# A change to a kernel

A Trainium2 kernel in raw Bass. Each change is traced through the code before it is run; then its result is given, and at the end why.

## The inputs

From the reference program:

~~~python
D_MODEL = 1024
BATCH = 1
SEQ = 1024
DEPTH = 2
GRID_W = 64
CTX_LEN = 256
ROPE_BASE = 10000.0
A_HEADS = 4
A_DQK = D_MODEL // (8 * A_HEADS)
A_DV = 2 * A_DQK
A_WIDTH = A_HEADS * A_DV
A_QK = A_HEADS * 2 * A_DQK
Q_BLOCK = 128
B_HEADS = 4
B_DK = D_MODEL // (4 * B_HEADS)
B_DV = D_MODEL // (4 * B_HEADS)
B_WIDTH = B_HEADS * B_DV
B_QK = B_HEADS * B_DK
RET_CHUNK = 128
RET_LOG_GAMMA = tuple(math.log(1.0 - 2.0 ** (-5 - h)) for h in range(B_HEADS))
C_GROUPS = 4
C_WIDTH = D_MODEL // 4
C_GW = C_WIDTH // C_GROUPS
POOL_WINDOWS = (2, 4, 8, 16)
D_WIDTH = D_MODEL // 4
CONV_K = 31
MIX_WIDTH = A_WIDTH + B_WIDTH + C_WIDTH + D_WIDTH
D_FF = ((8 * D_MODEL + 3 * 256 - 1) // (3 * 256)) * 256
COL_SIZES = (A_QK, A_WIDTH, B_QK, B_WIDTH, A_QK, B_QK, B_WIDTH, B_WIDTH, C_WIDTH, 2 * D_WIDTH)
CTX_COLS = A_QK + A_WIDTH + B_QK + B_WIDTH
IN_COLS = sum(COL_SIZES)
kernel_name = 'hybrid_diffusion_parallel_groups'
_drawn_inputs = setup_inputs
def setup_inputs(seed: int = 0) -> dict:
    key = jax.random.key(seed)
    ks = jax.random.split(key, 28)
    L, D = DEPTH, D_MODEL
    def nrm(k, shape, s):
        return jax.random.normal(k, shape, jnp.float32) * s
    def gain(k, shape):
        return 1.0 + 0.1 * jax.random.normal(k, shape, jnp.float32)
    return {
        'x': nrm(ks[0], (BATCH, SEQ, D), 1.0),
        'c': nrm(ks[1], (BATCH, D), 1.0),
        'ctx': nrm(ks[2], (BATCH, CTX_LEN, D), 1.0),
        'c_ctx': nrm(ks[3], (D,), 1.0),
        'w_ada': nrm(ks[4], (L, D, 6 * D), 0.5 * D ** -0.5),
        'b_ada': nrm(ks[5], (L, 6 * D), 0.02),
        'g_pre_mix': gain(ks[6], (L, D)),
        'g_post_mix': gain(ks[7], (L, D)),
        'g_pre_ffn': gain(ks[8], (L, D)),
        'g_post_ffn': gain(ks[9], (L, D)),
        'w_in': nrm(ks[10], (L, D, IN_COLS), D ** -0.5),
        'w_out': nrm(ks[11], (L, MIX_WIDTH, D), MIX_WIDTH ** -0.5),
        'lam_q1': nrm(ks[12], (L, A_DQK), 0.1),
        'lam_k1': nrm(ks[13], (L, A_DQK), 0.1),
        'lam_q2': nrm(ks[14], (L, A_DQK), 0.1),
        'lam_k2': nrm(ks[15], (L, A_DQK), 0.1),
        'g_subln': gain(ks[16], (L, A_DV)),
        'w_pool': nrm(ks[17], (L, C_GROUPS, C_GW, C_GW), C_GW ** -0.5),
        's_pool': 0.5 + 0.1 * jax.random.normal(ks[18], (L, C_WIDTH), jnp.float32),
        'conv_w': nrm(ks[19], (L, CONV_K, 1, D_WIDTH), CONV_K ** -0.5),
        'conv_b': nrm(ks[20], (L, D_WIDTH), 0.02),
        'conv_ln_g': gain(ks[21], (L, D_WIDTH)),
        'conv_ln_b': nrm(ks[22], (L, D_WIDTH), 0.02),
        'w_conv_out': nrm(ks[23], (L, D_WIDTH, D_WIDTH), D_WIDTH ** -0.5),
        'w_ffn_gate': nrm(ks[24], (L, D, D_FF), D ** -0.5),
        'w_ffn_up': nrm(ks[25], (L, D, D_FF), D ** -0.5),
        'w_ffn_down': nrm(ks[26], (L, D_FF, D), D_FF ** -0.5),
    }
def setup_inputs(seed=0):
    import zlib
    import numpy as np
    out = dict(_drawn_inputs(seed))
    spreads = {}
    factors = {'lam_q1': 26.857,
     'lam_k1': 5.361,
     'lam_q2': 8.0,
     'lam_k2': 200.0,
     'conv_b': 8.0,
     'conv_ln_g': 2.724,
     'conv_ln_b': 35.899,
     'g_subln': 3.816,
     's_pool': 3.522}
    for name, (base, spread) in spreads.items():
        noise = np.random.default_rng([zlib.crc32(name.encode()), seed]).standard_normal(out[name].shape)
        drawn = base * np.exp(spread * noise) if base else spread * noise
        out[name] = jnp.asarray(drawn.astype(out[name].dtype))
    for name, factor in factors.items():
        out[name] = (out[name] * factor).astype(out[name].dtype)
    return out
~~~

## The kernel

This version passes the check below. Parts that the changes do not touch are left out, as marked.

~~~python
import math
from contextlib import ExitStack
import numpy as np
import concourse.bass as bass
from concourse import mybir
ALU = mybir.AluOpType
ACT = mybir.ActivationFunctionType
AX = mybir.AxisListType
F32 = mybir.dt.float32
F16 = mybir.dt.float16
P = 128
D = 1024
KD = D // P
LAYERS = 2
CTX, LAT = 256, 1024
TOK = CTX + LAT
NTILE = TOK // P
CT = CTX // P
DFF = 2816
NF = DFF // P
FPARTS = (8, 6, 8)
NIN = 22
HA, DQ, DV = 4, 32, 64
HB, DK = 4, 64
TAPS, HALF = 31, 15
PADW = HALF + CTX + HALF + LAT + HALF
SEG = ((HALF, 0, CTX), (2 * HALF + CTX, CTX, LAT))
WS, XS = 64.0, 16.0
# ... lines 29 to 35 stand in the diff
SMALLS = {"g_pre": KD * 2, "g_post": KD * 2, "conv_w": 2 * TAPS, "conv_b": 2, "ln_g": 2, "ln_b": 2,
          "s_pool": 2, "g_sub": 1}
SM_AT = {}
_at = 0
# ... lines 40 to 43 left out
def spans(t0, t1=TOK):
    return [(a, min(a + 512, t1)) for a in range(t0, t1, 512)]
def halves(l):
    return ((0, 512), (512, TOK)) if l < LAYERS - 1 else ((CTX, 768), (768, TOK))
# ... lines 48 to 50 left out
        last = l == LAYERS - 1
        for first in (1, 3):
# ... lines 53 to 57 left out
STEPS = norm_steps()
H_STEPS = [s for s in STEPS if s[0] % 2 == 0]
Y_STEPS = [s for s in STEPS if s[0] % 2]
# ... lines 61 to 63 left out
def rows_before(inst, half):
    kind = Y_STEPS if inst % 2 else H_STEPS
    return KD * ([s[0] for s in kind].index(inst) + half)
class Chain:
    def __init__(self, eng, s):
        self.eng, self.s, self.base, self.k = eng, s, 0, 0
    def link(self, ins):
        ins.then_inc(self.s, 1)
        self.k += 1
        self.eng.wait_ge(self.s, self.base + self.k)
# ... lines 74 to 79 left out
def build(nc, a, out):
    with ExitStack() as ctx:
        def sb(name, shape, dt=F32):
            return ctx.enter_context(nc.sbuf_tensor(name, shape, dt))
        def sem(name):
            return ctx.enter_context(nc.semaphore(name))
        R = sb("R", [P, 32, TOK])
        X = sb("X", [P, 4 * PADW])
        stage = sb("stage", [P, 2, KD, P])
        whi = sb("whi", [P, 2, KD, P], F16)
        wlo = sb("wlo", [P, 2, KD, P], F16)
# ... lines 91 to 93 left out
        SW = sb("SW", [P, 768])
        T = sb("T", [P, 1024])
# ... lines 96 to 111 left out
        PS = ctx.enter_context(nc.psum_tensor("PS", [P, 8, 512], F32))
        R16 = R[:, :, :].rearrange("p r t -> p (r t)").bitcast(F16).rearrange("p (r t) -> p r t", r=32)
        PSF = PS[:, :, :].rearrange("p b t -> p (b t)")
        def hl(row, part, c0, c1):
            return R16[:, row, part * TOK + c0:part * TOK + c1]
        def hlr(row, n, part, c0, w):
            return R16[:, row:row + n, bass.ds(part * TOK + c0, w)]
        def slot(s, t0=0, t1=TOK):
# ... lines 120 to 125 left out
        def half_row(row, part, c0, c1, l):
            a0, a1 = next(h for h in halves(l) if h[0] <= c0 < h[1])
            at = 2 * a0 + part * (a1 - a0) - a0
            return R16[:, row, at + c0:at + c1]
# ... lines 130 to 161 left out
        ada_rows = SW[:, 512:640]
        pv_head, o_cols = PS[:, 7, 0:P], PS[:, 7, 256:512]
        headT = SW[:, 0:512].rearrange("p (h c) -> p h c", h=HA)
# ... lines 165 to 170 stand in the diff
            b_tab=32, gate_tanh=4, roped_ps=12, roped=12, d_tab=16,
            states_zero=1, tr_ps=NTILE, v_tok=NTILE, k_tok=NTILE, vw=NTILE, kv_ps=NTILE, state=NTILE - 1, kv_fwd=NTILE - 1,
            state_fwd=NTILE - 1,
# ... lines 174 to 185 stand in the diff
        ring_landed = [sem(f"ring_landed{j}") for j in range(3)]
        S |= {n: sem(n) for n in "scores nbias maxed exps w wt_ps wt pv pv_out".split()}
        X16 = X[:, :].bitcast(F16)
# ... lines 189 to 200 left out
        def stacks(l):
            return [(m, i, j, c0, c1) for m, (i, c0, c1) in enumerate(rotary(l)) for j in range(4)]
        def at(name, l):
            return PER_LAYER[name] * l
# ... lines 205 to 211 stand in the diff
            at = l * LAYER_UNITS
            for name, q, h, n, _ in stages():
                if (name, q, h) == (stage, part, half):
                    return at
                at += n
        def gemm_list():
            out_ = []
            for l in range(LAYERS):
                for _, _, _, n, K in stages():
                    out_ += [K] * n
            return out_
        UK = gemm_list()
# ... lines 224 to 229 stand in the diff
            return sum(t < NTILE - 1 for t in B_ORDER[:i + 1])
        def first_tok(l):
            return CTX if l == LAYERS - 1 else 0
        def segs(l):
            return SEG[1:] if first_tok(l) else SEG
        def ffn_passes(l):
            out_, done = [], 0
# ... lines 237 to 260 left out
        def heads_before(l, run, name):
            total = 0
            for x in range(l + 1):
                for kind, _, nt, nk in attend_runs(x):
                    if (x, kind) == (l, run):
                        return total
                    per = {"scores": 2, "exps": 2, "wt_ps": len(key_groups(nk)), "wt": len(key_groups(nk)),
# ... lines 268 to 281 left out
        ADA_FFN = 3 * KD
# ... lines 283 to 288 left out
        ADA_F0 = ada0(1) - ADA_FFN
# ... lines 290 to 294 left out
        def pairs(eng, n, body, start=0):
            for i in range(2 * start):
                body(i, i, 0)
            if n > 2 * start + 2:
                with eng.Fori(start, n // 2 - 1) as r:
                    for j in range(2):
                        body(2 * r + j, j, r)
            for j in range(2):
                body(n - 2 + j, j, n // 2 - 1)
        @block.sync
        def _(sp):
# ... lines 306 to 310 left out
            for name, dst in (("ident", ident), ("rtab", rtab)):
                sp.dma_start(dst[:, :], a[name]).then_inc(S["consts"], 16)
# ... lines 313 to 316 left out
                             ).then_inc(ada_landed[i % KD], 16)
            def modulation(i, j):
                sp.wait_ge(S["ada_used"], i + (ADA_F0 - 1))
# ... lines 320 to 325 stand in the diff
                    for j in range(2):
                        sp.dma_start(stage[:, j, 0:K, :], src[j]).then_inc(w_landed[j], 16)
                    start = 1
                if start == n // 2:
                    return
                with sp.Fori(start, n // 2) as r:
                    for j in range(2):
                        sp.wait_ge(S["w_lo"], 2 * r + (u0 + j - 1))
                        sp.dma_start(stage[:, j, 0:K, :], src[bass.ds(2 * r + j, 1)].rearrange("a p k m -> p (a k) m")
                                     ).then_inc(w_landed[j], 16)
                        if then:
                            then(r, j)
            for l in range(LAYERS):
# ... lines 339 to 372 left out
                                     ).then_inc(ring_landed[j], 16)
                stream(unit0(l, "out") + 2, KD - 2, KD, a["w_out"][l][2:KD])
                stream(unit0(l, "out", 0, 1), KD, KD, a["w_out"][l])
# ... lines 376 to 383 stand in the diff
                            sp.wait_ge(S["vec_ready"], 2)
                            sp.dma_start(bada[:, 0:ADA_FFN], a["b_ada"][:, ADA_F0:ADA_F0 + ADA_FFN]).then_inc(S["b_ada"], 16)
                            for j in range(2):
                                modulation(j, j)
                            stream(unit0(l, "gu", q, 1) + 2, 2 * nf - 2, KD, gu[2:2 * nf], lambda r, j: modulation(2 * r + (2 + j), j))
                            stream(unit0(l, "down", q), KD, nf, down, lambda r, j: modulation(2 * r + (2 * nf + j), j))
                        else:
# ... lines 391 to 398 stand in the diff
                for d in range(KD):
                    sp.wait_ge(S["h_rows"], rows_before(4 * LAYERS - 1, h) + d + 1)
                    sp.dma_start(out[d][:, a0 - CTX:a1 - CTX], R[:, H + d, a0:a1]).then_inc(S["out_done"], 16)
            sp.wait_ge(S["out_done"], 2 * 16 * KD)
# ... lines 403 to 409 stand in the diff
                def products(k, c0, c1):
                    for q, (w, part) in enumerate(((whi, 0), (whi, 1), (wlo, 0))):
                        row = hl(row0 + k, part, c0, c1) if half_of is None else half_row(row0 + k, part, c0, c1, half_of)
                        last = mm(slot(j, t0, t1)[:, c0 - t0:c1 - t0], w[:, j, k, :], row,
                                  start=(k == 0 and q == 0), stop=(k == K - 1 and q == 2))
                    return last
                if rows_from is None:
                    for c0, c1 in spans(t0, t1):
                        for k in range(K):
# ... lines 419 to 434 stand in the diff
                    pe.wait_ge(S["y_sq_used"], (KD - 1) * (Y_STEPS.index(STEPS[k]) + 1))
                else:
                    pe.wait_ge(S["h_sq_used"], (KD - 1) * (H_STEPS.index(STEPS[k]) + 1))
                for x in range((a1 - a0) // P):
                    last = mm(PS[:, 7, x:x + 1], xrow(0)[:, a0 + x * P:a0 + (x + 1) * P], ones[:, 0:1], start=True, stop=True)
                last.then_inc(S["sumsq"], 1)
            def spread(k):
                inst, a0, a1 = STEPS[k]
                pe.wait_ge(S["diag"], k + 1)
# ... lines 444 to 462 left out
            def ada_final(unit, dst):
                pe.wait_ge(S["ada_rows"], unit + (evacuated(0) + 1))
                mm(dst, ada_rows, pick, start=True, stop=True).then_inc(S["ada_done"], 1)
            def ffn_modulation(i, j, turn):
                if not (isinstance(i, int) and i == 0):
# ... lines 468 to 473 stand in the diff
                NG, keys, done = len(groups), nk * P, tiles_before(l, run)
                def scores(r, h, c, shape=None):
                    n = 4 * r + h
                    if not (isinstance(r, int) and n == 0):
                        pe.wait_ge(s("exps"), 2 * n + (c - 1) + before("exps"))
                    if shape is not None:
                        modulation_end(*shape)
                    if c and NG == 3 and not (isinstance(r, int) and n < 2):
                        pe.wait_ge(s("wt"), NG * n - NG + before("wt"))
# ... lines 483 to 487 left out
                def turn(r, h, p):
                    n = 4 * r + h
                    k0, m = groups[p]
# ... lines 491 to 501 left out
                def values(r, h, p):
                    n = 4 * r + h
                    k0, m = groups[p]
# ... lines 505 to 515 left out
                def modulation(r, h):
                    for i in ada_step(l, run, h):
                        j = i % ADA_SLOTS[l]
                        pe.wait_ge(ring_landed[j], 16 * (l + 1) * r + (LAT // P * 16 * l + 16 * (i // ADA_SLOTS[l] + 1)))
                        ada_part(PS[:, 7, P:2 * P], ring[j])
# ... lines 521 to 594 left out
            for l in range(LAYERS):
# ... lines 596 to 762 left out
                for q, nf, h, a0, a1, done in ffn_passes(l):
                    n = 2 * nf
                    if q == 0 and h == 0:
                        for i in range(n):
                            gemm_unit(unit0(l, "gu") + i, i % 2, KD, U, x0, rows_before(4 * l + 2, 0) if i == 0 else None, x1, l)
# ... lines 768 to 784 stand in the diff
                        norm_hook(i, OUT_SLOTS[0] if l < LAYERS - 1 else LAST_SLOTS, step_of(4 * l + 3, 0))
                pe.wait_ge(S["slot_free"], unit0(l + 1, "in"))
                k = step_of(4 * l + 3, 1)
# ... lines 788 to 793 left out
        def _(act):
            A = nc.scalar.activation
            own = Chain(act, S["act_own"])
            def hi_part(v, j, K):
                act.wait_ge(w_landed[j], 8 * v + (16 - 8 * j))
# ... lines 799 to 808 stand in the diff
                        hi_part(nxt, 1 - j, UK[u0 + 1])
                    act.wait_ge(S["units"], nxt)
                    evac(i, j, r)
                pairs(act, n, body)
            def ada_out(unit, src):
                act.wait_ge(S["ada_used"], unit + 1)
                A(ada_rows, src, ACT.Copy).then_inc(S["ada_rows"], 1)
# ... lines 816 to 829 left out
            def modulated(k, d):
# ... lines 831 to 833 left out
                row = wrow(d)
# ... lines 835 to 851 left out
            def attend(l, run, t_first, nt, nk):
                s, before = (lambda n: S[n]), (lambda n: heads_before(l, run, n))
                groups = key_groups(nk)
                NG, keys, done = len(groups), nk * P, tiles_before(l, run)
# ... lines 856 to 942 left out
            for l in range(LAYERS):
# ... lines 944 to 1063 left out
                for q, nf, h, a0, a1, done in ffn_passes(l):
                    def ffn_evac(i, j, r):
# ... lines 1066 to 1080 left out
                    def down_evac(i, j, r):
                        if q == 0:
                            A(R[:, bass.ds(Y + i, 1), t0:], slot(j, t0), ACT.Copy, scale=UNS).then_inc(S["slot_free"], 1)
                    def with_rows(evac, first):
                        if l or q:
                            return evac
                        def f(i, j, r):
# ... lines 1088 to 1096 stand in the diff
                            u = unit0(l, "down", q, half) + i
                            if u + 1 < len(UK):
                                hi_part(u + 1, 1 - i % 2, UK[u + 1])
                            if half:
                                norm_slot(i, OUT_SLOTS[0] if l < LAYERS - 1 else LAST_SLOTS, k3)
                            act.wait_ge(S["slot_free"], u + 1)
# ... lines 1103 to 1112 left out
        def _(dve):
            TS, TT, STT = nc.vector.tensor_scalar, nc.vector.tensor_tensor, nc.vector.scalar_tensor_tensor
            RED = nc.vector.tensor_reduce
            own = Chain(dve, S["dve_own"])
            def lo_part(v, j, K):
# ... lines 1118 to 1127 stand in the diff
                        lo_part(nxt, 1 - j, UK[u0 + 1])
                    evac(i, j, r)
                pairs(dve, n, body)
            def inverse_root(k):
                inst, a0, a1 = STEPS[k]
                n = (a1 - a0) // P
                dve.wait_ge(S["sumsq"], k + 1)
                TS(per_tok[:, 0, 0:n], PS[:, 7, 0:n], 1.0 / D, 1e-6, ALU.mult, ALU.add).then_inc(S["mean_sq"], 1)
                dve.wait_ge(S["root"], k + 1)
# ... lines 1137 to 1165 left out
            def add_rows(k, row0, rows):
                inst, a0, a1 = STEPS[k]
                l, norm = inst // 4, inst % 4 // 2
                def scale(d):
# ... lines 1170 to 1310 left out
            for l in range(LAYERS):
# ... lines 1312 to 1342 left out
                    def f(i, j, r):
                        for x in range(taps):
                            tap(1, taps * i + (first_tap + x))
# ... lines 1346 to 1460 left out
                def gated(n):
                    tok = slice((n + tq) * P, (n + tq + 1) * P)
                    dve.wait_ge(S["yt_ps"], at("yt_ps", l) + n + 1)
                    gates = R[:, G + 6:G + 10, tok]
                    own.link(TT(gates, PS[:, 3, :].rearrange("p (j t) -> p j t", j=4), gates, ALU.mult))
                    TT(gates[:, 0:2, :], gates[:, 0:2, :], gates[:, 2:4, :], ALU.add).then_inc(S["yb_sum"], 1)
# ... lines 1467 to 1492 left out
                for v in range(A_UNITS):
                    lo_part(u0 + 16 + v + 1, (v + 1) % 2, KD)
                    for m, (i, c0, c1) in enumerate(rotary(l)):
                        if i != v - 1:
                            continue
                        w, row = c1 - c0, arow(i)
# ... lines 1499 to 1525 left out
                for q, nf, h, a0, a1, done in ffn_passes(l):
                    def ffn_evac(i, j, r):
# ... lines 1528 to 1543 left out
                        continue
                    def down_evac(i, j, r):
                        if q:
                            dve.wait_ge(S["units"], i + (unit0(l, "down", q) + 1))
# ... lines 1548 to 1559 stand in the diff
                            u = unit0(l, "down", q, half) + i
# ... lines 1561 to 1566 stand in the diff
                            STT(row, slot(i % 2, b0, b1), UNS, row, ALU.mult, ALU.add).then_inc(S["slot_free"], 1)
                k = step_of(4 * l + 3, 1)
                inverse_root(k)
                add_rows(k, Y, range(KD))
# ... lines 1571 to 1574 left out
        def _(pool):
            TT = nc.gpsimd.tensor_tensor
            own = Chain(pool, S["pool_own"])
            def add_square(k, d):
                inst, a0, a1 = STEPS[k]
                ready, used, n = ("y_sq_ready", "y_sq_used", Y_STEPS.index(STEPS[k])) if inst % 2 else \
# ... lines 1581 to 1587 left out
            def root(k):
# ... lines 1589 to 1607 left out
            for l in range(LAYERS):
                t0 = first_tok(l)
                u0 = unit0(l, "in")
# ... lines 1611 to 1621 left out
                for j in range(2):
                    pool.wait_ge(S["slot_free"], u0 + 3 + j)
                    src = Gpad[:, 2 + j, :]
# ... lines 1625 to 1645 left out
                for run, t_first, nt, nk in attend_runs(l):
                    done = tiles_before(l, run)
                    with pool.Fori(0, nt) as r:
                        pool.wait_ge(S["o_var"], r + (done + 1))
# ... lines 1650 to 1653 left out
                    add_square(k1, d)
                for i in range(KD):
                    norm_slot(i, OUT_SLOTS[l], k1)
# ... lines 1657 to 1662 stand in the diff
                for i in range(KD):
                    norm_slot(i, OUT_SLOTS[0] if l < LAYERS - 1 else LAST_SLOTS, k3)
                    add_square(k, i)
# ... lines 1666 to 1670 left out
def _tables():
    f = np.float32
    tok = np.arange(LAT)
    row, col = (tok // 64).astype(f), (tok % 64).astype(f)
    def rope(d):
        nf = d // 4
        inv = (f(10000.0) ** (-np.arange(nf, dtype=f) / f(nf))).astype(f)
# ... lines 1678 to 1725 left out
    tokens = np.concatenate([i["ctx"][0], i["x"][0]])
# ... lines 1727 to 1736 left out
    for q, nf in enumerate(FPARTS):
# ... lines 1738 to 1764 left out
~~~

## The check

Each version is built for the chip and then run in the instruction-level simulator with its race detector on. The run must end, and the outputs must be finite and agree with the reference within bounds. A version can fail by a data race, a semaphore race, a deadlock, NaN or inf, wrong values, a read of memory that it has not written, or a refusal by the build. The simulator fills memory that was never written with NaN and refuses most reads of bytes that still belong to an earlier tile.

## Change 1, to the kernel above

~~~diff
--- before.py
+++ after.py
@@ -29,7 +29,7 @@
 UNS = 1.0 / (WS * XS)
 H, U, G, Y = 0, 8, 16, 24
 CD_UNITS, B_UNITS, A_UNITS = 6, 10, 6
-LAYER_UNITS = NIN + 2 * KD + 2 * (NF + FPARTS[0]) + KD * (len(FPARTS) + 1)
+LAYER_UNITS = NIN + 2 * KD + 4 * FPARTS[0] + KD * (len(FPARTS) + 1)
 LAM_INIT = [0.8 - 0.6 * math.exp(-0.3 * l) for l in range(LAYERS)]
 LOG_GAMMA = [math.log(1.0 - 2.0 ** (-5 - h)) for h in range(HB)]
 SCORE = DQ ** -0.5 / (XS * XS)
@@ -165,6 +165,7 @@
         cross = rtab[:, 0:8]
         wend = rtab[:, 8:16]
         g128 = rtab[:, 16:18]
+        PAIRS = KD // 2
         PER_LAYER = dict(
             cd_tab=64, pads_zero=1, glu=2, conv=TAPS * 4, pooled=2, pool_ps=6, pool_hi=6, pool_done=6,
             mean_ps=1, centered=2, cd_sq=2, var_ps=1, ln_root=1, zed=2, zed_tanh=2, silu=2, pw_ps=6, pw_hi=6, pw_done=6,
@@ -174,12 +175,17 @@
             sc_ps=NTILE, masked=NTILE, y_ps=NTILE, y_mid=NTILE, y_sq=NTILE, y_var=NTILE, y_pow=NTILE, y_norm=NTILE,
             yt_ps=NTILE, yb_sum=NTILE, yb_hi=NTILE, yb_done=NTILE,
             a_tab=64, perm_ps=12, rot=12, rot_hi=12, rot_lo=12, stk_ps=48, stk_act=24, stk_dve=24,
-            vt_ps=NTILE, vt_done=NTILE, g_tanh=NF + FPARTS[0], ffn_hi=NF + FPARTS[0], ffn_lo=NF + FPARTS[0])
+            vt_ps=NTILE, vt_done=NTILE, g_tanh=2 * FPARTS[0], ffn_hi=2 * FPARTS[0], ffn_lo=2 * FPARTS[0],
+            t_sum=4 * PAIRS, t_hi=4 * PAIRS, t_lo=4 * PAIRS,
+            s_sum=4 * (NF - FPARTS[0]), s_hi=7 * (NF - FPARTS[0]), s_lo=7 * (NF - FPARTS[0]), s_done=7 * (NF - FPARTS[0]),
+            s_first=NF - FPARTS[0], s_read=7 * (NF - FPARTS[0]), s_tanh=2 * (NF - FPARTS[0]),
+            s_prod=3 * (NF - FPARTS[0]), s_half=2 * (NF - FPARTS[0]), s_low=2 * (NF - FPARTS[0]))
         S = {n: sem(n) for n in
              ("consts smalls b_ada csil c_tanh lam_dots lam_exp ada_used ada_rows ada_done pick vec_ready small_const w_hi w_lo units "
-              "slot_free act_own dve_own pool_own h_in out_done y_sq_ready y_sq_used h_sq_ready h_sq_used sumsq mean_sq root diag spread inv u_scaled u_hi u_done h_rows "
+              "slot_free act_own dve_own pool_own h_in out_done y_sq_ready y_sq_used h_sq_ready h_sq_used sumsq mean_sq root diag spread inv u_scaled u_hi u_done h_rows h_saved h_back "
               "o_ps o_sum o_var o_pow o_norm ot_ps ot_hi ot_done").split()}
         S |= {n: sem(n) for n in PER_LAYER}
+        gu_landed = [sem(f"gu_landed{j}") for j in range(2)]
         ada_landed = [sem(f"ada_landed{i}") for i in range(KD)]
         w_landed = [sem(f"w_landed{j}") for j in range(2)]
         ffn_ring_landed = [sem(f"ffn_ring_landed{j}") for j in range(2)]
@@ -205,7 +211,7 @@
         def stages():
             out_ = [("in", 0, 0, NIN, KD), ("out", 0, 0, KD, KD), ("out", 0, 1, KD, KD)]
             for q, nf in enumerate(FPARTS):
-                out_ += [("gu", q, h, 2 * nf, KD) for h in ((0, 1) if q == 0 else (0,))]
+                out_ += [("gu", q, h, 2 * nf, KD) for h in ((0, 1) if q == 0 else ())]
                 out_ += [("down", q, h, KD, nf) for h in ((0, 1) if q == len(FPARTS) - 1 else (0,))]
             return out_
         def unit0(l, stage, part=0, half=0):
@@ -224,6 +230,49 @@
         assert len(UK) == LAYERS * LAYER_UNITS
         def row_lat(l, after_mix=True):
             return CTX if l == LAYERS - 1 else 0
+        h_save = nc.dram_tensor("h_save", (KD, P, TOK), F32, kind="Internal").ap()
+        R_H16 = R16[:, H:H + KD, :].rearrange("p r t -> p (r t)")
+        R_Y = R[:, Y:Y + KD, :].rearrange("p r t -> p (r t)")
+        def half_tok(l):
+            return (TOK - first_tok(l)) // 2
+        def pieces(l):
+            if first_tok(l):
+                return [(0, 512, (halves(l)[0][0], halves(l)[1][0]))]
+            return [(0, 256, (0, 256)), (256, 384, (512, 896))]
+        def piece_in(l, n):
+            return [(o, w, cols[n]) for o, w, cols in pieces(l)]
+        def t_item(l, i, part):
+            w = half_tok(l)
+            return R_H16[:, bass.ds(2 * w * i + w * part, w)]
+        def t_row(l, i):
+            return R_Y[:, bass.ds(half_tok(l) * i, half_tok(l))]
+        PRODUCTS = (0, "t2", "t3", "t1", "t4", 2, 3)
+        READ = (None, 1, 2, 4, 5, 6, 7)
+        S_SUMS = X[:, 3200:3200 + 2048].rearrange("p (s k m) -> p s k m", s=4, k=PAIRS)
+        S_OF = {1: 1, 2: 2, 3: 0, 6: 3}
+        S_RAW = {0: (0, 0), 4: (1, PAIRS), 5: (0, PAIRS)}
+        def s_temp(l, n):
+            return (X[:, 640 * n:640 * n + 640], T[:, 0:640], SW[:, 0:640])[max(n - 3, 0)][:, 0:half_tok(l)]
+        def s_slot(nf, t):
+            return t % 4 if t < 2 or nf % 4 == 0 else (t + 2) % 4
+        def s_bank(nf, t, o, w):
+            at = 1024 * s_slot(nf, t) + (512 if o else 0)
+            return PSF[:, at:at + w]
+        def s_place(nf, t):
+            x = s_slot(nf, t)
+            return x // 2, PAIRS * (x % 2)
+        def s_base(l, q, per):
+            return per * (l * (NF - FPARTS[0]) + sum(FPARTS[1:q]))
+        def s_ahead(nf, t):
+            n = 7 * nf
+            if nf % 4 == 0:
+                first, then = ((2, 3), ()) if t == 0 else ((t + 3,), ())
+            else:
+                first, then = {0: ((), (2,)), 1: ((), (3, 4))}.get(t, ((t + 3,), ()))
+            return [x for x in first if x < n], [x for x in then if x < n]
+        def s_free(nf, t):
+            before = [x for x in range(t) if s_slot(nf, x) == s_slot(nf, t)]
+            return before[-1] if before else None
         block = ctx.enter_context(nc.Block())
         B_ORDER = [1, 0] + list(range(NTILE - 1, CT - 1, -1))
         def fwd_products(i):
@@ -320,6 +369,9 @@
                 sp.dma_start(ffn_ring[j].rearrange("p (k m) -> p k m", k=KD),
                              a["w_ada"][bass.ds(i + ADA_F0, 1)].rearrange("a p k m -> p (a k) m")
                              ).then_inc(ffn_ring_landed[j], 16)
+            def stream_one(u, K, src):
+                sp.wait_ge(S["w_lo"], u - 1)
+                sp.dma_start(stage[:, u % 2, 0:K, :], src).then_inc(w_landed[u % 2], 16)
             def stream(u0, n, K, src, then=None):
                 start = 0
                 if u0 == 0:
@@ -376,8 +428,12 @@
                 f0 = 0
                 for q, nf in enumerate(FPARTS):
                     gu, down = a["w_gu"][l][2 * f0:2 * (f0 + nf)], a[f"w_down{q}"][l]
-                    stream(unit0(l, "gu", q), 2 * nf, KD, gu)
                     if q == 0:
+                        stream(unit0(l, "gu", q), 10, KD, gu[0:10])
+                        sp.wait_ge(S["h_rows"], rows_before(4 * l + 1, 1) + KD)
+                        for d in range(KD):
+                            sp.dma_start(h_save[d], R[:, H + d, :]).then_inc(S["h_saved"], 16)
+                        stream(unit0(l, "gu", q) + 10, 2 * nf - 10, KD, gu[10:2 * nf])
                         stream(unit0(l, "gu", q, 1), 2, KD, gu[0:2])
                         if l == 0:
                             sp.wait_ge(S["u_done"], rows_before(4, 0))
@@ -391,8 +447,27 @@
                             stream(unit0(l, "gu", q, 1) + 2, 2 * nf - 2, KD, gu[2:2 * nf])
                             stream(unit0(l, "down", q), KD, nf, down)
                     else:
-                        stream(unit0(l, "down", q), KD, nf, down)
-                        if q == len(FPARTS) - 1:
+                        u = unit0(l, "down", q)
+                        for p in range(nf):
+                            for j in range(2):
+                                if p == 0:
+                                    sp.wait_ge(S["w_lo"], u - 1 + j)
+                                else:
+                                    sp.wait_ge(S["s_lo"], s_base(l, q, 7) + 7 * p - 1)
+                                    sp.wait_ge(S["s_sum"], s_base(l, q, 4) + 4 * p)
+                                sp.dma_start(stage[:, j, :, :], gu[2 * p + j]).then_inc(gu_landed[j], 16)
+                        sp.wait_ge(S["s_lo"], s_base(l, q, 7) + 7 * nf - 1)
+                        sp.wait_ge(S["s_sum"], s_base(l, q, 4) + 4 * nf)
+                        if q < len(FPARTS) - 1:
+                            stream(u, KD, nf, down)
+                        else:
+                            stream(u, 2, nf, down[0:2])
+                            sp.wait_ge(S["s_done"], s_base(l, q, 7) + 7 * nf)
+                            sp.wait_ge(S["h_saved"], 16 * KD * (l + 1))
+                            for d in range(2, KD):
+                                stream_one(u + d, nf, down[d])
+                                for x in ((0, 1), (2,), (3,), (4,), (5,), (6, 7))[d - 2]:
+                                    sp.dma_start(R[:, H + x, :], h_save[x]).then_inc(S["h_back"], 16)
                             stream(unit0(l, "down", q, 1), KD, nf, down)
                     f0 += nf
             for h, (a0, a1) in enumerate(halves(LAYERS - 1)):
@@ -403,7 +478,7 @@
         @block.tensor
         def _(pe):
             mm = nc.tensor.matmul
-            def gemm_unit(u, j, K, row0, t0, rows_from=None, t1=TOK, half_of=None):
+            def gemm_unit(u, j, K, row0, t0, rows_from=None, t1=TOK, half_of=None, ready=("u_done", 1)):
                 pe.wait_ge(S["w_lo"], u + 1)
                 if not (isinstance(u, int) and u < 2):
                     pe.wait_ge(S["slot_free"], u - 1)
@@ -419,16 +494,19 @@
                             last = products(k, c0, c1)
                 else:
                     for k in range(K):
-                        pe.wait_ge(S["u_done"], rows_from + k + 1)
+                        pe.wait_ge(S[ready[0]], rows_from + ready[1] * (k + 1))
                         for c0, c1 in spans(t0, t1):
                             last = products(k, c0, c1)
                 last.then_inc(S["units"], 1)
-            def gemm(u0, n, K, row0, t0, then=lambda i, j, r: None, rows_from=None, t1=TOK, half_of=None):
+            def gemm(u0, n, K, row0, t0, then=lambda i, j, r: None, rows_from=None, t1=TOK, half_of=None, first_unit=None):
                 def body(i, j, r):
                     first = isinstance(i, int) and i == 0
+                    if first and first_unit is not None:
+                        first_unit()
+                        return
                     gemm_unit(i + u0, j, K, row0, t0, rows_from if first else None, t1, half_of)
                     then(i, j, r)
-                pairs(pe, n, body, start=int(u0 == 0 or rows_from is not None))
+                pairs(pe, n, body, start=int(u0 == 0 or rows_from is not None or first_unit is not None))
             def per_token(k):
                 inst, a0, a1 = STEPS[k]
                 if inst % 2:
@@ -468,6 +546,39 @@
                     ada_final(i + (ADA_F0 - 1), PSF[:, bass.ds(2 * i + (7 * 512 - 2), 2)])
                 pe.wait_ge(ffn_ring_landed[j], 16 * turn + 16)
                 ada_part(PS[:, 6, 0:P], ffn_ring[j])
+            def strassen(l, q, nf):
+                u = unit0(l, "down", q)
+                done, read = s_base(l, q, 7), s_base(l, q, 7)
+                pe.wait_ge(S["t_lo"], at("t_lo", l + 1))
+                for t in range(7 * nf):
+                    p, b = divmod(t, 7)
+                    tokens = PRODUCTS[b]
+                    pe.wait_ge(S["s_lo"], done + t + 1)
+                    prev = s_free(nf, t)
+                    if prev is None:
+                        pe.wait_ge(S["slot_free"], u - 1 if t == 0 else u)
+                        if s_slot(nf, t) == 3 and l == 0 and q == 1:
+                            pe.wait_ge(S["vec_ready"], 3)
+                    elif prev % 7 == 0:
+                        pe.wait_ge(S["s_first"], s_base(l, q, 1) + prev // 7 + 1)
+                    else:
+                        pe.wait_ge(S["s_read"], read + 7 * (prev // 7) + READ[prev % 7])
+                    j, k0 = s_place(nf, t)
+                    for k in range(PAIRS):
+                        for x, (w, part) in enumerate(((whi, 0), (whi, 1), (wlo, 0))):
+                            for o, n, cols in pieces(l):
+                                if isinstance(tokens, str):
+                                    row = t_item(l, 4 * k + int(tokens[1]) - 1, part)[:, o:o + n]
+                                else:
+                                    c = cols[tokens % 2]
+                                    row = half_row(U + k + (PAIRS if tokens >= 2 else 0), part, c, c + n, l)
+                                last = mm(s_bank(nf, t, o, n), w[:, j, k0 + k, :], row,
+                                          start=(k == 0 and x == 0), stop=(k == PAIRS - 1 and x == 2))
+                    last.then_inc(S["s_done"], 1)
+            def down_first(l, q, nf, t0, t1):
+                pe.wait_ge(S["s_read"], s_base(l, q, 7) + 7 * (nf - 1) + READ[4])
+                gemm_unit(unit0(l, "down", q), 0, nf, G, t0, s_base(l, q, 2), t1, ready=("s_low", 2))
+                pe.wait_ge(S["s_read"], s_base(l, q, 7) + 7 * nf)
             def attend(l, run, t_first, nt, nk):
                 s, before = (lambda n: S[n]), (lambda n: heads_before(l, run, n))
                 groups = key_groups(nk)
@@ -768,17 +879,22 @@
                             norm_hook(i, GATE_SLOTS, step_of(4 * l + 1, 1))
                         continue
                     with_ada = l == 0 and q == 0
-                    gemm(unit0(l, "gu", q, h), n, KD, U, a0,
-                         *([ffn_modulation] if with_ada else []), t1=a1, half_of=l,
-                         **({} if q else {"rows_from": rows_before(4 * l + 2, 1)}))
-                    pe.wait_ge(S["ffn_lo"], at("ffn_lo", l) + done + nf)
+                    if q:
+                        strassen(l, q, nf)
+                    else:
+                        gemm(unit0(l, "gu", q, h), n, KD, U, a0,
+                             *([ffn_modulation] if with_ada else []), t1=a1, half_of=l,
+                             rows_from=rows_before(4 * l + 2, 1))
+                        pe.wait_ge(S["ffn_lo"], at("ffn_lo", l) + 2 * nf)
                     if q < last_q:
                         gemm(unit0(l, "down", q), KD, nf, G, t0,
-                             *([lambda i, j, r: ffn_modulation(i + 2 * nf, j, r + nf)] if with_ada else []))
+                             *([lambda i, j, r: ffn_modulation(i + 2 * nf, j, r + nf)] if with_ada else []),
+                             first_unit=(lambda: down_first(l, q, nf, t0, TOK)) if q else None)
                         if with_ada:
                             ada_final(ada0(1) - 1, PSF[:, 7 * 512 + 2 * ADA_FFN - 2:7 * 512 + 2 * ADA_FFN])
                         continue
-                    for i in range(KD):
+                    down_first(l, q, nf, x0, x1)
+                    for i in range(1, KD):
                         gemm_unit(unit0(l, "down", q) + i, i % 2, nf, G, x0, None, x1)
                     for i in range(KD):
                         gemm_unit(unit0(l, "down", q, 1) + i, i % 2, nf, G, y0, None, y1)
@@ -799,10 +915,66 @@
                 if not (isinstance(v, int) and v < 2):
                     act.wait_ge(S["units"], v - 1)
                 A(whi[:, j, 0:K, :], stage[:, j, 0:K, :], ACT.Copy, scale=WS).then_inc(S["w_hi"], 1)
-            def units(u0, n, evac):
+            def block_hi(l, q, nf, t):
+                p, b = divmod(t, 7)
+                prev = s_free(nf, t)
+                if prev is not None:
+                    act.wait_ge(S["s_done"], s_base(l, q, 7) + prev + 1)
+                else:
+                    act.wait_ge(S["units"], unit0(l, "down", q) - (1 if t < 2 else 0))
+                j, k0 = s_place(nf, t)
+                if b in S_OF:
+                    act.wait_ge(S["s_sum"], s_base(l, q, 4) + 4 * p + S_OF[b] + 1)
+                    w = S_SUMS[:, S_OF[b], :, :]
+                else:
+                    x, k = S_RAW[b]
+                    act.wait_ge(gu_landed[x], 16 * (s_base(l, q, 1) + p + 1))
+                    w = stage[:, x, k:k + PAIRS, :]
+                A(whi[:, j, k0:k0 + PAIRS, :], w, ACT.Copy, scale=-WS if b == 4 else WS).then_inc(S["s_hi"], 1)
+            def strassen(l, q, nf):
+                done, read, prod, low = s_base(l, q, 7), s_base(l, q, 7), s_base(l, q, 3), s_base(l, q, 2)
+                def gate_tanh(p, n):
+                    act.wait_ge(S["s_read"], read + 7 * p + 6 + n)
+                    if p:
+                        act.wait_ge(S["s_low"], low + 2 * p - 1 + n)
+                    A(s_temp(l, 4 + n), s_temp(l, n), ACT.Tanh, scale=UNS * 0.5).then_inc(S["s_tanh"], 1)
+                def half_hi(p, n):
+                    act.wait_ge(S["s_prod"], prod + 3 * p + 2 + n)
+                    for o, w, c in piece_in(l, n):
+                        last = A(hl(G + p, 0, c, c + w), s_temp(l, 4 + n)[:, o:o + w], ACT.Copy)
+                    last.then_inc(S["s_half"], 1)
+                for t in range(7 * nf):
+                    p, b = divmod(t, 7)
+                    first, then = s_ahead(nf, t)
+                    for x in first:
+                        block_hi(l, q, nf, x)
+                    if t == 7 * nf - 1:
+                        act.wait_ge(S["s_done"], done + 7 * nf - 2)
+                        u = unit0(l, "down", q)
+                        hi_part(u, 0, UK[u])
+                    if b == 0:
+                        if p:
+                            gate_tanh(p - 1, 1)
+                            half_hi(p - 1, 0)
+                        act.wait_ge(S["s_done"], done + t + 1)
+                        for o, w, _ in pieces(l):
+                            last = A(s_temp(l, 0)[:, o:o + w], s_bank(nf, t, o, w), ACT.Copy)
+                        last.then_inc(S["s_first"], 1)
+                    if b == 1 and p:
+                        half_hi(p - 1, 1)
+                    if b == 6:
+                        gate_tanh(p, 0)
+                    for x in then:
+                        block_hi(l, q, nf, x)
+                gate_tanh(nf - 1, 1)
+                half_hi(nf - 1, 0)
+                half_hi(nf - 1, 1)
+            def units(u0, n, evac, after=None):
                 def body(i, j, r):
                     nxt = u0 + i + 1
-                    if isinstance(i, int):
+                    if isinstance(i, int) and i == n - 1 and after is not None:
+                        after()
+                    elif isinstance(i, int):
                         if nxt < len(UK):
                             hi_part(nxt, 1 - j, UK[nxt])
                     else:
@@ -1088,9 +1260,22 @@
                             evac(i, j, r)
                             ada_out(i + (ADA_F0 + first), PS[:, 6, 0:P])
                         return f
-                    units(unit0(l, "gu", q, h), 2 * nf, with_rows(ffn_evac, 0))
+                    def with_sums(evac):
+                        def f(i, j, r):
+                            evac(i, j, r)
+                            act.wait_ge(S["t_sum"], i + (at("t_sum", l) + 1))
+                            A(t_item(l, i, 0), t_row(l, i), ACT.Copy).then_inc(S["t_hi"], 1)
+                        return f
+                    def first_blocks():
+                        for t in range(2):
+                            block_hi(l, q + 1, FPARTS[q + 1], t)
+                    if q:
+                        strassen(l, q, nf)
+                    else:
+                        act.wait_ge(S["h_saved"], 16 * KD * (l + 1))
+                        units(unit0(l, "gu", q, h), 2 * nf, with_rows(with_sums(ffn_evac), 0))
                     if q < last_q:
-                        units(unit0(l, "down", q), KD, with_rows(down_evac, 2 * nf))
+                        units(unit0(l, "down", q), KD, with_rows(down_evac, 2 * nf), first_blocks)
                         continue
                     for half, (b0, b1) in enumerate(halves(l)):
                         for i in range(KD):
@@ -1118,10 +1303,83 @@
                 dve.wait_ge(S["w_hi"], v + 1)
                 STT(wlo[:, j, 0:K, :], stage[:, j, 0:K, :], WS, whi[:, j, 0:K, :],
                     ALU.mult, ALU.subtract).then_inc(S["w_lo"], 1)
-            def units(u0, n, evac, wait=True):
+            def block_lo(l, q, nf, t):
+                b = t % 7
+                dve.wait_ge(S["s_hi"], s_base(l, q, 7) + t + 1)
+                j, k0 = s_place(nf, t)
+                if b in S_OF:
+                    w = S_SUMS[:, S_OF[b], :, :]
+                else:
+                    x, k = S_RAW[b]
+                    w = stage[:, x, k:k + PAIRS, :]
+                STT(wlo[:, j, k0:k0 + PAIRS, :], w, -WS if b == 4 else WS, whi[:, j, k0:k0 + PAIRS, :],
+                    ALU.mult, ALU.subtract).then_inc(S["s_lo"], 1)
+            def strassen(l, q, nf):
+                done, read, prod, low = s_base(l, q, 7), s_base(l, q, 7), s_base(l, q, 3), s_base(l, q, 2)
+                def gather(t, dst, src, after):
+                    p, b = divmod(t, 7)
+                    dve.wait_ge(S["s_done"], done + t + 1)
+                    if after:
+                        dve.wait_ge(S["s_read"], read + 7 * p + after)
+                    else:
+                        dve.wait_ge(S["s_first"], s_base(l, q, 1) + p + 1)
+                    for o, w, _ in pieces(l):
+                        last = TT(s_temp(l, dst)[:, o:o + w], s_temp(l, src)[:, o:o + w], s_bank(nf, t, o, w), ALU.add)
+                    last.then_inc(S["s_read"], 1)
+                def gated(p, n):
+                    dve.wait_ge(S["s_tanh"], low + 2 * p + 1 + n)
+                    last = STT(s_temp(l, 4 + n), s_temp(l, 4 + n), 1.0, s_temp(l, n), ALU.add, ALU.mult)
+                    if n == 0:
+                        last.then_inc(S["s_prod"], 1)
+                        dve.wait_ge(S["s_prod"], prod + 3 * p + 1)
+                    else:
+                        own.link(last)
+                    dve.wait_ge(S["s_read"], read + 7 * p + (4, 5)[n == 0])
+                    STT(s_temp(l, 4 + n), s_temp(l, 4 + n), 2.0 ** -17, s_temp(l, (2, 3)[n]), ALU.mult, ALU.mult
+                        ).then_inc(S["s_prod"], 1)
+                def half_lo(p, n):
+                    dve.wait_ge(S["s_half"], low + 2 * p + 1 + n)
+                    for o, w, c in piece_in(l, n):
+                        last = TT(hl(G + p, 1, c, c + w), s_temp(l, 4 + n)[:, o:o + w], hl(G + p, 0, c, c + w), ALU.subtract)
+                    last.then_inc(S["s_low"], 1)
+                for t in range(7 * nf):
+                    p, b = divmod(t, 7)
+                    first, then = s_ahead(nf, t)
+                    for x in first:
+                        block_lo(l, q, nf, x)
+                    if t == 7 * nf - 1:
+                        u = unit0(l, "down", q)
+                        lo_part(u, 0, UK[u])
+                    if b == 0 and p:
+                        half_lo(p - 1, 0)
+                        gated(p - 1, 1)
+                    if b == 1:
+                        gather(t, 1, 0, 0)
+                        if p:
+                            half_lo(p - 1, 1)
+                    if b == 2:
+                        gather(t, 2, 1, 1)
+                    if b == 3:
+                        gather(t, 3, 2, 2)
+                        gather(t, 1, 1, 1)
+                    if b == 4:
+                        gather(t, 2, 2, 3)
+                    if b == 5:
+                        gather(t, 0, 0, 0)
+                    if b == 6:
+                        gated(p, 0)
+                        gather(t, 1, 1, 4)
+                    for x in then:
+                        block_lo(l, q, nf, x)
+                half_lo(nf - 1, 0)
+                gated(nf - 1, 1)
+                half_lo(nf - 1, 1)
+            def units(u0, n, evac, after=None):
                 def body(i, j, r):
                     nxt = u0 + i + 1
-                    if isinstance(i, int):
+                    if isinstance(i, int) and i == n - 1 and after is not None:
+                        after()
+                    elif isinstance(i, int):
                         if nxt < len(UK):
                             lo_part(nxt, 1 - j, UK[nxt])
                     else:
@@ -1548,12 +1806,25 @@
                             row = R[:, bass.ds(Y + i, 1), t0:]
                             STT(row, slot(j, t0).rearrange("p (a t) -> p a t", a=1), UNS, row,
                                 ALU.mult, ALU.add).then_inc(S["slot_free"], 1)
-                    units(unit0(l, "gu", q, h), 2 * nf, ffn_evac)
+                    def with_sums(evac):
+                        def f(i, j, r):
+                            evac(i, j, r)
+                            dve.wait_ge(S["t_hi"], i + (at("t_hi", l) + 1))
+                            TT(t_item(l, i, 1), t_row(l, i), t_item(l, i, 0), ALU.subtract).then_inc(S["t_lo"], 1)
+                        return f
+                    def first_blocks():
+                        for t in range(2):
+                            block_lo(l, q + 1, FPARTS[q + 1], t)
+                    if q:
+                        strassen(l, q, nf)
+                    else:
+                        units(unit0(l, "gu", q, h), 2 * nf, with_sums(ffn_evac))
                     if q < last_q:
-                        units(unit0(l, "down", q), KD, down_evac)
+                        units(unit0(l, "down", q), KD, down_evac, first_blocks)
+                        if l == 0 and q == 0:
+                            modulation(2, ADA_F0, ADA_FFN, 7 * 512)
                         continue
                     if l == 0:
-                        modulation(2, ADA_F0, ADA_FFN, 7 * 512)
                         dve.wait_ge(S["vec_ready"], 3)
                     for half, (b0, b1) in enumerate(halves(l)):
                         for i in range(KD):
@@ -1561,6 +1832,8 @@
                             if u + 1 < len(UK):
                                 lo_part(u + 1, 1 - i % 2, UK[u + 1])
                             if half:
+                                if i == 2:
+                                    dve.wait_ge(S["h_back"], 16 * KD * (l + 1))
                                 norm_slot(i, OUT_SLOTS[0] if l < LAYERS - 1 else LAST_SLOTS, k3, Y)
                             dve.wait_ge(S["units"], u + 1)
                             row = R[:, Y + i, b0:b1]
@@ -1657,6 +1930,45 @@
                     add_square(step_of(4 * l + 1, 1), i)
                 for i in range(2 * FPARTS[0]):
                     norm_slot(i, GATE_SLOTS, step_of(4 * l + 1, 1))
+                pool.wait_ge(S["u_done"], rows_before(4 * l + 2, 1) + KD)
+                for k in range(PAIRS):
+                    for m in range(4):
+                        dst = t_row(l, 4 * k + m)
+                        for o, w, (c1, c2) in pieces(l):
+                            row = lambda r, part, c: half_row(U + k + (PAIRS if r else 0), part, c, c + w, l)
+                            d = dst[:, o:o + w]
+                            if m == 0:
+                                own.link(TT(d, row(0, 0, c2), row(0, 0, c1), ALU.subtract))
+                                own.link(TT(d, d, row(0, 1, c2), ALU.add))
+                                last = TT(d, d, row(0, 1, c1), ALU.subtract)
+                            elif m == 1:
+                                own.link(TT(d, row(1, 0, c2), t_row(l, 4 * k)[:, o:o + w], ALU.subtract))
+                                last = TT(d, d, row(1, 1, c2), ALU.add)
+                            elif m == 2:
+                                own.link(TT(d, row(1, 0, c2), row(0, 0, c2), ALU.subtract))
+                                own.link(TT(d, d, row(1, 1, c2), ALU.add))
+                                last = TT(d, d, row(0, 1, c2), ALU.subtract)
+                            else:
+                                own.link(TT(d, t_row(l, 4 * k + 1)[:, o:o + w], row(1, 0, c1), ALU.subtract))
+                                last = TT(d, d, row(1, 1, c1), ALU.subtract)
+                        last.then_inc(S["t_sum"], 1)
+                        if m < 2:
+                            pool.wait_ge(S["t_sum"], at("t_sum", l) + 4 * k + m + 1)
+                for q in range(1, len(FPARTS)):
+                    nf, sums = FPARTS[q], s_base(l, q, 4)
+                    for p in range(nf):
+                        a11, a12, a21, a22 = (stage[:, j, k:k + PAIRS, :] for j in range(2) for k in (0, PAIRS))
+                        s1, s2, s3, s4 = (S_SUMS[:, x, :, :] for x in range(4))
+                        for j in range(2):
+                            pool.wait_ge(gu_landed[j], 16 * (s_base(l, q, 1) + p + 1))
+                        TT(s1, a21, a22, ALU.add).then_inc(S["s_sum"], 1)
+                        pool.wait_ge(S["s_sum"], sums + 4 * p + 1)
+                        TT(s2, s1, a11, ALU.subtract).then_inc(S["s_sum"], 1)
+                        TT(s3, a11, a21, ALU.subtract).then_inc(S["s_sum"], 1)
+                        pool.wait_ge(S["s_sum"], sums + 4 * p + 2)
+                        if p:
+                            pool.wait_ge(S["s_lo"], s_base(l, q, 7) + 7 * p)
+                        TT(s4, a12, s2, ALU.subtract).then_inc(S["s_sum"], 1)
                 for d in range(KD):
                     add_square(k3, d)
                 k = step_of(4 * l + 3, 1)
~~~

### Trace

1. Hunks in order.
   - `LAYER_UNITS` now uses `4 * FPARTS[0]`.
   - New `PER_LAYER` counts `t_*` and `s_*`, plus semaphores `h_saved`, `h_back` and `gu_landed[2]`.
   - `stages()` loses "gu" for q>0.
   - Helpers: `h_save` in DRAM; `t_item` over H, `t_row` over Y; `S_SUMS` at X[3200:5248]; temps in X, T and SW; `s_slot`, `s_ahead`, `s_free`.
   - sync: saves H, streams gu pairs through `stage`, restores H.
   - tensor: `strassen`, `down_first`, `first_unit`.
   - scalar and vector: `block_hi`/`block_lo`, `strassen`, `with_sums`, `first_blocks`; `modulation(2, ...)` moves after q=0.
   - gpsimd: T sums into Y, S sums into X.

2. Units. 22+8+8, then 16+16, then down 8+8+8+8, gives 102. The constant is 22+16+32+32 = 102, so the assert holds. All starts are even, so unit parity and stage index agree. `unit0(l,"gu",q)` for q>0 returns None, and the printed uses are all for q == 0.

3. Is the algebra right? With A11/A12 in stage 0 and A21/A22 in stage 1: s1=A21+A22, s2=s1-A11, s3=A11-A21, s4=A12-s2. T1=B12-B11, T2=B22-T1, T3=B22-B12, T4=T2-B21; each gpsimd branch adds the matching lo parts with the right sign. Products b=0..6 are A11·B11, s2·T2, s3·T3, s1·T1, -A22·T4, A12·B21, s4·B22. Gathers: temp1=P1+P6, temp2=temp1+P7, temp3=temp2+P5 (C22), temp1+=P5, temp2-=P4 (C21), temp0+=P2 (C11), temp1+=P3 (C12). That is Winograd's form. Gate is temps 0 and 1, up is 2 and 3. The factor 0.5·2^-20·16 = 2^-17 matches.

4. Shapes. Layer 0: `half_tok` 640, pieces 256+384, columns (0,256) and (512,896), covering 0..1280 once. Layer 1: 512, columns (256,768). No piece crosses a half in `half_row`, and each is at most 512 wide in one bank. T items: 16·1280 = 20480 fp16, exactly the H rows. T rows: 16·640 = 10240 = the Y rows. X has 4·1325 = 5300 columns, and `S_SUMS` ends at 5248. SW[0:640] and T[0:640] fit.

5. Slot rotation, nf=8: slots t%4. Block t+3 is prepared at t, and its predecessor t-1 is awaited by `s_done`. nf=6: slots 0,1,0,1,2,3,0...; block 2 after t=0, blocks 3 and 4 after t=1, then t+3 at each t. In both, the last two blocks (54,55 or 40,41) use slots 2 and 3, hence weight buffer 1. `hi_part(u, 0)` waits `s_done` for 7nf-2, so buffer 0 is free. `READ=(None,1,2,4,5,6,7)` matches one increment per gather and two at b=3; b=0 is covered by `s_first`.

6. Does PSUM reuse collide? `t=0` waits `slot_free` u-1, later first uses wait u. Slot 3 covers banks 6 and 7, which hold modulation results in layer 0; `pe.wait_ge(S["vec_ready"], 3)` closes that, and the vector queue issues that modulation before its strassen. `down_first` waits through READ[4], so banks 0..3 are read out; the second wait precedes the next unit. The body of `slot` is left out.

7. Stage reuse. For p=0 the load waits `w_lo` u-1+j, which is the previous lo on that stage. For p=1: `s_lo` ≥ 6 covers raw blocks 0,4,5, and `s_sum` ≥ 4 covers all pool reads. Pool's s1..s3 are therefore also past blocks 1,2,3, while s4 waits `s_lo` ≥ 7p. At q=2, p=0 there is no s4 wait; but the gu DMA waited for `w_lo` increments issued after all q=1 block_lo on the FIFO vector queue. Closed.

8. Can `gu_landed` be met by another load? Load p+1 is issued only after the consumers of p, so each threshold belongs to one DMA per semaphore. `w_landed` still counts only units.

9. Temps. Scalar overwrites temp0 at the next b=0 after `half_hi(p-1,0)` waited prod+3(p-1)+2, which follows the vector reads. temp4 and temp5 are rewritten after `s_low` 2p-1+n, the right half_lo. temp1 at next b=1 follows `gated(p-1,1)`, which waited `s_tanh`. temp2 and temp3 are rewritten by the vector engine after `half_lo(p-1,n)` waited `s_half`, which scalar gives after waiting `s_prod` for the vector engine's own reads. Same-engine reads after writes carry waits: gather `after` values 1,2,1,3,4 cover the right producers.

10. Cyclic wait across b=6/b=0? Scalar b=6: block_hi, then gate_tanh(p,0) needs s_read 7p+6 from vector b=5. Vector b=6: block_lo, gated(p,0), gather. Scalar b=0: gate_tanh(p-1,1) needs read 7p; half_hi(p-1,0) needs prod 2; then `s_first`. Vector b=0 needs that tanh, then b=1 needs `s_first`. Each wait points backward. First blocks: scalar waits `units` u-1 before the last evacuation, and sync needs `w_lo` ≥ u, given by lo in the body of unit n-2. No cycle.

11. T sums. Pool waits all u_done of both halves, so Y and H are no longer needed by the norms. Scalar waits `h_saved` before writing T into H. Does the q=0 down evacuation overwrite Y before t_lo reads it? The down gemm waits `ffn_lo` for i=15, issued after t_lo(14). Item 15 is in Y row 7 (layer 0) or row 6 (layer 1), evacuated only after later `w_lo` increments. Ordered. Inside pool, `own.link` and the `t_sum` wait for m<2 guard T1 and T2.

12. H save and restore. Save follows `h_rows` +KD. Sync loads ten gu units before that wait, so the rows must come from hooks in units before lo of unit 10. `GATE_SLOTS` is left out, so this stays a small risk. Restore waits `s_done` for all of q=2 and `h_saved`; groups 2+1+1+1+1+2 = 8 rows. `stream_one` waits at most w_lo u+6, reached in half 0, so the vector wait at i==2 of half 1 can be met. Whether norm_slot 0 or 1 touches H is left out. Layer 1 saves everything again after h_rows, which follow `h_back`.

13. `down_first` waits `s_low` base+2(k+1), both halves of each G row, since half_lo runs n=0 then n=1. G overwrites for p=0 follow `s_done`, which PE gives after the earlier down matmuls in order.

14. SW[512:640] is `ada_rows`, but the last `ada_final` precedes PE's strassen, and the tanh into SW comes later. `ffn_ring` placement is left out. Were it inside X[3200:], pool's first sums could meet the last ring read; the lines printed do not show it there. Operands are legal: gpsimd stays in SBUF, vector gathers have one PSUM input. The added semaphores number about seventeen.

15. Weighing. No printed line fails. The riskiest new access is T overwriting H, closed by `act.wait_ge(S["h_saved"], 16 * KD * (l + 1))` and, on return, by `dve.wait_ge(S["h_back"], 16 * KD * (l + 1))`. Remaining doubts are the hidden hook slots (a hang) and the `ffn_ring` address (a race). The forecast is that the version passes.

Verdict before the run: it passes the check (chance of passing: 76 in 100).

### Result

The version passed the check. It also gave the right result on a Trainium2 chip.

## Why change 1 passed

A near version deadlocked:

~~~text
DeadlockException: Deadlock detected!
simulate(): machine quiescent with 7 timeline(s) still parked — deadlock:
  Core 0: SP waits for DVE, DVE waits for SP.
  The program has branches, so an instruction said to be still to come may never run.
  Core 0: SP is stuck at I-577 (DMACopy, kernel.py:374): w_lo (Sem114) is 87 and must be >= 88. DVE I-22712 (TensorScalarPtr, kernel.py:1304) would add 1, but comes 1 instruction after I-22711, where DVE is stuck; 96 more instructions would add to it.
[cut]
~~~

From that version to this one:

~~~diff
--- before.py
+++ after.py
@@ -1827,5 +1827,4 @@
                     if l == 0:
                         dve.wait_ge(S["vec_ready"], 3)
-                    dve.wait_ge(S["h_back"], 16 * KD * (l + 1))
                     for half, (b0, b1) in enumerate(halves(l)):
                         for i in range(KD):
@@ -1834,4 +1833,6 @@
                                 lo_part(u + 1, 1 - i % 2, UK[u + 1])
                             if half:
+                                if i == 2:
+                                    dve.wait_ge(S["h_back"], 16 * KD * (l + 1))
                                 norm_slot(i, OUT_SLOTS[0] if l < LAYERS - 1 else LAST_SLOTS, k3, Y)
                             dve.wait_ge(S["units"], u + 1)
~~~

The easiest place to break is the restore of H, because SP and DVE each wait on the other inside the last down stage. In layer 0, `unit0` for that stage gives u = 22+16+32+8+8 = 86. After `strassen`, DVE has issued `lo_part(u, 0, UK[u])`, so `w_lo` can reach 87. `stream_one` for d = 2 needs 87 and passes, and two H rows follow it (32 of the 128 increments). For d = 3 it needs 88.

In the near version the `h_back` wait stood before the half loop, so DVE parked before the `lo_part` for unit 87. The message matches: "w_lo (Sem114) is 87 and must be >= 88", with the adding instruction 1 after the one where DVE is stuck. That DVE's wait is `h_back` is likely; the printed message does not name it.

In this version `if i == 2:` inside `if half:` lets all of half 0 run first. The last `stream_one` (d = 7) needs 92, and half 0 supplies that at i = 4. All 8 rows then return, giving 128. The rule comes from the code and the message: a wait must not precede, on its own queue, the increments that its producer still needs. The version passed in the simulator and on the chip.

The trace in hindsight. Step 12 decided it: "`stream_one` waits at most w_lo u+6, reached in half 0" is right, 92 in layer 0, and it is exactly what the near version broke. Step 15 ranked the H and T reuse first and named both guard lines. 

Some doubts rested on left-out lines: `GATE_SLOTS` and `norm_slot` 0 and 1 in step 12, the body of `slot` in step 6, and the `ffn_ring` address in step 14. The passing run settles that none of them hangs or is reported as a race in the simulator. The correct chip run shows no harm there in that run, but does not prove the order.

To carry over. When a change makes one queue interleave paced weight loads with restores that another queue awaits, compute the highest semaphore value the loads need, and check that the waiting queue issues that increment before its wait.
